# A change to a kernel

A Trainium2 kernel in Tile. Each change is traced through the code before it is run; then its result is given, and at the end why.

## The inputs

From the reference program:

~~~python
D_MODEL = 1024
BATCH = 1
SEQ = 512
DEPTH = 2
CHUNK = 64
Q_BLOCK = 128
N_A_LAYERS = DEPTH // 2
N_B_LAYERS = DEPTH - N_A_LAYERS
CONV_WIDTH = 31
D_FF = 4 * D_MODEL
N_HEADS = 8
QK_NOPE_DIM = 128
QK_ROPE_DIM = 64
QK_HEAD_DIM = QK_NOPE_DIM + QK_ROPE_DIM
V_HEAD_DIM = 128
Q_LORA_RANK = 384
KV_LORA_RANK = 256
ROPE_BASE = 10000.0
RMS_EPS = 1e-6
LN_EPS = 1e-5
kernel_name = "yoco_conformer_conv_mla_hybrid"
_drawn_inputs = setup_inputs
def setup_inputs(seed: int = 0) -> dict:
    key = jax.random.key(seed)
    ks = jax.random.split(key, 40)
    f32 = jnp.float32
    def nrm(k, shape, fan_in):
        return jax.random.normal(k, shape, f32) * (fan_in ** -0.5)
    def gain(k, shape):
        return 1.0 + 0.1 * jax.random.normal(k, shape, f32)
    def bias(k, shape):
        return 0.02 * jax.random.normal(k, shape, f32)
    D = D_MODEL
    return {
        "x": jax.random.normal(ks[0], (BATCH, SEQ, D), f32),
        "mix_pre_g": gain(ks[1], (DEPTH, D)),
        "mix_post_g": gain(ks[2], (DEPTH, D)),
        "ffn_pre_g": gain(ks[3], (DEPTH, D)),
        "ffn_post_g": gain(ks[4], (DEPTH, D)),
        "w_ff1": nrm(ks[5], (DEPTH, D, D_FF), D),
        "w_ff2": nrm(ks[6], (DEPTH, D_FF, D), D_FF),
        "conv_w_pw1": nrm(ks[7], (N_A_LAYERS, D, 2 * D), D),
        "conv_b_pw1": bias(ks[8], (N_A_LAYERS, 2 * D)),
        "conv_w_dw": nrm(ks[9], (N_A_LAYERS, CONV_WIDTH, D), CONV_WIDTH),
        "conv_b_dw": bias(ks[10], (N_A_LAYERS, D)),
        "conv_ln_g": gain(ks[11], (N_A_LAYERS, D)),
        "conv_ln_b": bias(ks[12], (N_A_LAYERS, D)),
        "conv_w_pw2": nrm(ks[13], (N_A_LAYERS, D, D), D),
        "conv_b_pw2": bias(ks[14], (N_A_LAYERS, D)),
        "mla_w_dq": nrm(ks[15], (N_B_LAYERS, D, Q_LORA_RANK), D),
        "mla_q_norm_g": gain(ks[16], (N_B_LAYERS, Q_LORA_RANK)),
        "mla_w_uq": nrm(ks[17], (N_B_LAYERS, Q_LORA_RANK, N_HEADS * QK_HEAD_DIM), Q_LORA_RANK),
        "mla_w_o": nrm(ks[18], (N_B_LAYERS, N_HEADS * V_HEAD_DIM, D), N_HEADS * V_HEAD_DIM),
        "kv_in_g": gain(ks[19], (D,)),
        "kv_w_dkv": nrm(ks[20], (D, KV_LORA_RANK), D),
        "kv_norm_g": gain(ks[21], (KV_LORA_RANK,)),
        "kv_w_kr": nrm(ks[22], (D, QK_ROPE_DIM), D),
        "kv_w_uk": nrm(ks[23], (KV_LORA_RANK, N_HEADS * QK_NOPE_DIM), KV_LORA_RANK),
        "kv_w_uv": nrm(ks[24], (KV_LORA_RANK, N_HEADS * V_HEAD_DIM), KV_LORA_RANK),
    }
def setup_inputs(seed=0):
    import zlib
    import numpy as np
    out = dict(_drawn_inputs(seed))
    spreads = {}
    factors = {'conv_b_pw1': 2.948, 'conv_ln_b': 2.856, 'mla_q_norm_g': 3.893}
    for name, (base, spread) in spreads.items():
        noise = np.random.default_rng([zlib.crc32(name.encode()), seed]).standard_normal(out[name].shape)
        drawn = base * np.exp(spread * noise) if base else spread * noise
        out[name] = __import__('jax').numpy.asarray(drawn.astype(out[name].dtype))
    for name, factor in factors.items():
        out[name] = (out[name] * factor).astype(out[name].dtype)
    return out
~~~

## The kernel

This version passes the check below.

~~~python
from contextlib import ExitStack
import concourse.bass as bass
import concourse.tile as tile
from concourse import mybir
from concourse.masks import make_identity
from concourse._compat import with_exitstack
F32 = mybir.dt.float32
F32R = mybir.dt.float32r
AF = mybir.ActivationFunctionType
ALU = mybir.AluOpType
PSUM = bass.MemoryType.PSUM
P = 128
T = 512
D = 1024
KT = D // P
TAPS = 31
PAD = TAPS - 1
NH = 8
RMS_EPS = 1e-6
LN_EPS = 1e-5
NEG = -1.0e30
FULL = (0, T)
HA = (0, T // 2)
HB = (T // 2, T // 2)
VEC = {}
_n = 0
for _name, _w in (
    ("mix_pre0", 8), ("mix_pre1", 8), ("mix_post0", 8), ("mix_post1", 8),
    ("ffn_pre0", 8), ("ffn_pre1", 8), ("ffn_post0", 8), ("ffn_post1", 8),
    ("b_pw1", 16), ("w_dw", 8 * TAPS), ("b_dw", 8), ("ln_g", 8), ("ln_b", 8),
    ("b_pw2", 8), ("q_g", 3), ("kvin_g", 8), ("kv_g", 2),
):
    VEC[_name] = _n
    _n += _w
NVEC = _n
BLK = {}
_cols = []
def _blk(name, cols=1024):
    BLK[name] = len(_cols)
    _cols.append(cols)
for _c in range(8):
    _blk(("pw1", _c))
    _blk(("pw1", 8 + _c))
for _m in range(8):
    _blk(("pw2", _m))
def _ff(layer):
    for q in range(4):
        for m in range(8):
            _blk(("ff1", layer, q, m))
        for m in range(8):
            _blk(("ff2", layer, q, m))
_ff(0)
for _m in range(2):
    _blk(("dkv", _m))
_blk(("kr",))
for _m in range(3):
    _blk(("dq", _m))
for _p in range(4):
    _blk(("uv", _p), 512)
    _blk(("uqr", _p), 384)
    for _h in (2 * _p, 2 * _p + 1):
        _blk(("ukq", _h), 640)
for _m in range(8):
    _blk(("wo", _m))
_ff(1)
NBLK = len(_cols)
CONV = "VGVVTTTT"
R = 4
NJ = 9
GROUPS = P // 32
T_BLOCKS = [c for c in range(KT) if CONV[c] == "T"]
CW_COLS = GROUPS * NJ * R
NBIG = 47
@with_exitstack
def trunk(ctx: ExitStack, tc: tile.TileContext, xT, wts, vec, rope, cw, out):
    nc = tc.nc
    const = ctx.enter_context(tc.tile_pool(name="const", bufs=1))
    wpool = ctx.enter_context(tc.tile_pool(name="wpool", bufs=1))
    work = ctx.enter_context(tc.tile_pool(name="work", bufs=1))
    ps = ctx.enter_context(tc.tile_pool(name="ps", bufs=1, space=PSUM))
    state = {"dma": 0, "split": 0}
    raws, blocks = {}, {}
    def load_block(i):
        n = _cols[i]
        raw = wpool.tile([P, 1024], F32, tag="raw", name=f"raw{i}", bufs=3)
        nc.sync.dma_start(out=raw[:, :n], in_=wts[i, :, :n])
        raws[i] = raw
    def split_block(i):
        n = _cols[i]
        raw = raws.pop(i)
        hi = wpool.tile([P, 1024], F32R, tag="wh", name=f"wh{i}", bufs=6)
        lo = wpool.tile([P, 1024], F32R, tag="wl", name=f"wl{i}", bufs=6)
        nc.scalar.activation(hi[:, :n], raw[:, :n], AF.Copy)
        nc.vector.tensor_tensor(
            out=lo[:, :n], in0=raw[:, :n], in1=hi[:, :n].bitcast(F32), op=ALU.subtract
        )
        blocks[i] = (hi, lo)
    def weight(key, ahead=2):
        i = BLK[key]
        while state["dma"] < min(NBLK, i + ahead + 3):
            load_block(state["dma"])
            state["dma"] += 1
        while state["split"] < min(NBLK, i + ahead + 1):
            split_block(state["split"])
            state["split"] += 1
        return blocks[i]
    vt = const.tile([P, NVEC], F32, name="vt")
    nc.scalar.dma_start(out=vt, in_=vec)
    def v(name, j):
        o = VEC[name] + j
        return vt[:, o : o + 1]
    h = [const.tile([P, T], F32, name=f"h{k}") for k in range(KT)]
    load_block(0)
    for k in range(4):
        nc.sync.dma_start(out=h[k], in_=xT[k])
    load_block(1)
    for k in range(4, KT):
        nc.sync.dma_start(out=h[k], in_=xT[k])
    state["dma"] = 2
    ident = const.tile([P, P], F32, name="ident")
    make_identity(nc, ident)
    ones = const.tile([P, P], F32, name="ones")
    nc.gpsimd.memset(ones, 1.0)
    cols = {}
    for dim in (D, 384, 256):
        col = const.tile([P, 1], F32, name=f"col{dim}")
        nc.gpsimd.memset(col, 1.0 / dim)
        cols[dim] = col
    meanmat = const.tile([P, P], F32, name="meanmat")
    nc.gpsimd.memset(meanmat, 1.0 / (D - P))
    uid = [0]
    def nm(s):
        uid[0] += 1
        return f"{s}_{uid[0]}"
    def mm_psum():
        return ps.tile([P, T], F32, tag="mm", name=nm("mm"), bufs=6)
    def tmp(tag="tmp", bufs=4):
        return work.tile([P, T], F32, tag=tag, name=nm(tag), bufs=bufs)
    def products(pt, o0, n, nk, w, x, x0):
        for k in range(nk):
            wh, wl = w(k)
            xh, xl = x(k)
            for j, (a, b) in enumerate(((wh, xh), (wh, xl), (wl, xh))):
                nc.tensor.matmul(
                    pt[:, o0 : o0 + n], lhsT=a, rhs=b[:, x0 : x0 + n],
                    start=(k == 0 and j == 0), stop=(k == nk - 1 and j == 2),
                )
    def block_products(key, X, t0, n, nk=KT, ahead=2, base=0):
        hi, lo = weight(key, ahead)
        pt = mm_psum()
        products(
            pt, 0, n, nk,
            lambda k: (hi[:, base + k * P : base + (k + 1) * P], lo[:, base + k * P : base + (k + 1) * P]),
            lambda k: X[k], t0,
        )
        return pt
    def split_scaled(src, g, t0, n, dst):
        hi, lo = dst
        s = slice(t0, t0 + n)
        nc.scalar.activation(hi[:, s], src[:, s], AF.Copy, scale=g)
        nc.vector.scalar_tensor_tensor(
            out=lo[:, s], in0=src[:, s], scalar=g, in1=hi[:, s].bitcast(F32),
            op0=ALU.mult, op1=ALU.subtract,
        )
    def big(name, dt=F32):
        return work.tile([P, T], dt, tag="big", name=nm(name), bufs=NBIG)
    def pair(name):
        return big(f"{name}h", F32R), big(f"{name}l", F32R)
    def add_square(acc, src, s, first, eng):
        if first:
            nc.scalar.activation(acc[:, s], src[:, s], AF.Square)
        else:
            sq = tmp()
            nc.scalar.activation(sq[:, s], src[:, s], AF.Square)
            eng.tensor_tensor(out=acc[:, s], in0=acc[:, s], in1=sq[:, s], op=ALU.add)
    def rsqrt_tiny(st, var, nb):
        i, y, a = (st[:, 4 * j : 4 * j + nb] for j in (1, 2, 3))
        I32 = mybir.dt.int32
        nc.vector.tensor_scalar(
            out=i.bitcast(I32), in0=var.bitcast(I32), scalar1=1, scalar2=None, op0=ALU.logical_shift_right
        )
        nc.vector.tensor_scalar(
            out=y.bitcast(I32), in0=i.bitcast(I32), scalar1=-1.0, scalar2=float(0x5F3759DF), op0=ALU.mult, op1=ALU.add
        )
        for _ in range(4):
            nc.vector.tensor_tensor(out=a, in0=y, in1=y, op=ALU.mult)
            nc.vector.scalar_tensor_tensor(out=a, in0=a, scalar=-0.5, in1=var, op0=ALU.mult, op1=ALU.mult)
            nc.vector.scalar_tensor_tensor(out=y, in0=a, scalar=1.5, in1=y, op0=ALU.add, op1=ALU.mult)
        return y
    def spread(r, t0, n, dst):
        bc = ps.tile([P, T], F32, tag="bc", name=nm("bc"), bufs=2)
        for b in range(n // P):
            dg = work.tile([P, P], F32, tag="dg", name=nm("dg"), bufs=4)
            nc.vector.tensor_scalar(out=dg, in0=ident, scalar1=r[:, b : b + 1], scalar2=None, op0=ALU.mult)
            nc.tensor.matmul(bc[:, b * P : (b + 1) * P], lhsT=ones, rhs=dg, start=True, stop=True)
        nc.scalar.activation(dst[:, t0 : t0 + n], bc[:, :n], AF.Copy)
    def sums(sm, o, src, t0, n, dim):
        for b in range(n // P):
            nc.tensor.matmul(
                sm[:, o + b : o + b + 1], lhsT=src[:, t0 + b * P : t0 + (b + 1) * P], rhs=cols[dim],
                start=True, stop=True,
            )
    def rsqrt_bc(acc, t0, n, dim, eps, dst):
        nb = n // P
        sm = ps.tile([P, 8], F32, tag="bc", name=nm("sm"), bufs=2)
        sums(sm, 0, acc, t0, n, dim)
        st = work.tile([P, 24], F32, tag="stat", name=nm("stat"), bufs=3)
        var = st[:, :nb]
        nc.vector.tensor_scalar(out=var, in0=sm[:, :nb], scalar1=eps, scalar2=None, op0=ALU.add)
        spread(rsqrt_tiny(st, var, nb), t0, n, dst)
    def residual(F, rho, g, t0, n):
        s = slice(t0, t0 + n)
        for m in range(KT):
            t = tmp()
            nc.vector.scalar_tensor_tensor(
                out=t[:, s], in0=F[m][:, s], scalar=v(g, m), in1=rho[:, s], op0=ALU.mult, op1=ALU.mult
            )
            nc.vector.tensor_tensor(out=h[m][:, s], in0=h[m][:, s], in1=t[:, s], op=ALU.add)
            yield m
    def prenorm(X, g, acc, t0, n, m):
        split_scaled(h[m], v(g, m), t0, n, X[m])
        if acc is not None:
            add_square(acc, h[m], slice(t0, t0 + n), m == 0, nc.gpsimd)
    def feed_forward(layer, X, r, F):
        for q in range(4):
            H = [None] * 8
            if q == 0:
                order = [(m, t) for t in (HA, HB) for m in range(4)] + [(m, FULL) for m in range(4, 8)]
            else:
                order = [(m, FULL) for m in range(8)]
            for m, (t0, n) in order:
                pt = block_products(("ff1", layer, q, m), X, t0, n)
                if H[m] is None:
                    H[m] = pair("H")
                s = slice(t0, t0 + n)
                z = tmp()
                nc.vector.scalar_tensor_tensor(
                    out=z[:, s], in0=pt[:, :n], scalar=0.0, in1=r[:, s], op0=ALU.max, op1=ALU.mult
                )
                nc.scalar.activation(H[m][0][:, s], z[:, s], AF.Square)
                zz = tmp()
                nc.gpsimd.tensor_tensor(out=zz[:, s], in0=z[:, s], in1=z[:, s], op=ALU.mult)
                nc.vector.tensor_tensor(
                    out=H[m][1][:, s], in0=zz[:, s], in1=H[m][0][:, s].bitcast(F32), op=ALU.subtract
                )
            if q == 3:
                order = [(m, FULL) for m in range(4)] + [(m, t) for t in (HA, HB) for m in range(4, 8)]
            else:
                order = [(m, FULL) for m in range(8)]
            for m, (t0, n) in order:
                pt = block_products(("ff2", layer, q, m), H, t0, n)
                s = slice(t0, t0 + n)
                if q == 0:
                    nc.scalar.activation(F[m][:, s], pt[:, :n], AF.Copy)
                else:
                    nc.vector.tensor_tensor(out=F[m][:, s], in0=pt[:, :n], in1=F[m][:, s], op=ALU.add)
                if q == 3:
                    yield m, (t0, n)
    def post_norm_groups(gen, F, rho_dst, on_half):
        acc = tmp("acc", 3)
        seen = {HA: 0, HB: 0}
        for m, (t0, n) in gen:
            add_square(acc, F[m], slice(t0, t0 + n), m == 0, nc.gpsimd if m < 6 else nc.vector)
            for t in (HA, HB):
                if (t0, n) == FULL or (t0, n) == t:
                    seen[t] += 1
                    if seen[t] == KT:
                        rsqrt_bc(acc, t[0], t[1], D, RMS_EPS, rho_dst)
                        on_half(t)
    def F_tiles():
        return [big("F") for _ in range(KT)]
    X = [pair("x") for _ in range(KT)]
    r0 = tmp("rbc", 4)
    acc = tmp("acc", 3)
    weight(("pw1", 0), 0)
    for k in range(KT):
        split_scaled(h[k], v("mix_pre0", k), 0, T, X[k])
    for k in range(KT):
        add_square(acc, h[k], slice(0, T), k == 0, nc.gpsimd)
    CO = [None] * KT
    UU = [const.tile([P, GROUPS, T // R + 8], F32, name=f"uu{j}") for j in range(2)]
    for uu in UU:
        nc.gpsimd.memset(uu[:, :, :8], 0.0)
    delta = const.tile([P, 32], F32, name="delta")
    nc.gpsimd.tensor_tensor(out=delta, in0=ident[:, 0:32], in1=ident[:, 32:64], op=ALU.add)
    for j in (2, 3):
        nc.gpsimd.tensor_tensor(out=delta, in0=delta, in1=ident[:, 32 * j : 32 * j + 32], op=ALU.add)
    cwt = const.tile([P, len(T_BLOCKS), CW_COLS], F32, name="cwt")
    nc.scalar.dma_start(out=cwt, in_=cw)
    def taps_vector(c, u):
        a0 = mm_psum()
        a1 = big("ca")
        nc.scalar.activation(a0, u, AF.Identity, scale=w_dw(c, 0), bias=v("b_dw", c))
        nc.gpsimd.memset(a1[:, 0:1], 0.0)
        nc.scalar.activation(a1[:, 1:], u[:, : T - 1], AF.Copy, scale=w_dw(c, 1))
        for d in range(2, TAPS):
            a = (a0, a1)[d % 2]
            nc.vector.scalar_tensor_tensor(
                out=a[:, d:], in0=u[:, : T - d], scalar=w_dw(c, d), in1=a[:, d:], op0=ALU.mult, op1=ALU.add
            )
            yield
        CO[c] = big("co")
        nc.vector.tensor_tensor(out=CO[c], in0=a0, in1=a1, op=ALU.add)
        yield
    def taps_gpsimd(c, u):
        CO[c] = big("co")
        nc.scalar.activation(CO[c], u, AF.Identity, scale=w_dw(c, 0), bias=v("b_dw", c))
        for d in range(1, TAPS):
            pr = big("pr")
            nc.scalar.activation(pr[:, d:], u[:, : T - d], AF.Copy, scale=w_dw(c, d))
            nc.gpsimd.tensor_tensor(out=CO[c][:, d:], in0=CO[c][:, d:], in1=pr[:, d:], op=ALU.add)
            yield
    toeplitz = {}
    def build_toeplitz(n):
        ts = toeplitz[n] = []
        for q in range(GROUPS * NJ // 4):
            w = big("tw")
            ts.append(w)
            nc.gpsimd.tensor_tensor(
                out=w.rearrange("p (a b) -> p a b", b=32),
                in0=delta[:, None, :].to_broadcast([P, 16, 32]),
                in1=cwt[:, n, 16 * q : 16 * q + 16, None].to_broadcast([P, 16, 32]),
                op=ALU.mult,
            )
            yield
    def taps_tensor(c, up):
        n = T_BLOCKS.index(c)
        uu = UU[n % 2]
        M = T // R
        for r in range(R):
            for g in range(GROUPS):
                nc.sync.dma_start(
                    out=uu[32 * r : 32 * r + 32, g, 8:], in_=up[32 * g : 32 * g + 32, r * M : (r + 1) * M]
                )
        pt = mm_psum()
        for g in range(GROUPS):
            for j in range(NJ):
                q = g * NJ + j
                nc.tensor.matmul(
                    pt[:, g * M : (g + 1) * M],
                    lhsT=toeplitz[n][q // 4][:, (q % 4) * P : (q % 4 + 1) * P],
                    rhs=uu[:, g, 8 - j : 8 - j + M],
                    start=(j == 0), stop=(j == NJ - 1),
                )
        vv = big("vv")
        nc.scalar.activation(vv, pt, AF.Copy)
        cp = big("cp")
        for r in range(R):
            for g in range(GROUPS):
                nc.sync.dma_start(
                    out=cp[32 * g : 32 * g + 32, r * M : (r + 1) * M], in_=vv[32 * r : 32 * r + 32, g * M : (g + 1) * M]
                )
        CO[c] = big("co")
        nc.vector.tensor_scalar(
            out=CO[c].rearrange("p (m r) -> p r m", r=R), in0=cp.rearrange("p (r m) -> p r m", r=R),
            scalar1=v("b_dw", c), scalar2=None, op0=ALU.add,
        )
    def w_dw(c, d):
        return v("w_dw", c * TAPS + PAD - d)
    vq, gq, tq = [], [], []
    built = [build_toeplitz(n) for n in range(len(T_BLOCKS))]
    def pump(q, n):
        while q and n:
            n -= 1
            try:
                next(q[0])
            except StopIteration:
                q.pop(0)
    for c in range(KT):
        pa = block_products(("pw1", c), X, 0, T)
        pg = block_products(("pw1", 8 + c), X, 0, T)
        if c == 0:
            rsqrt_bc(acc, 0, T, D, RMS_EPS, r0)
        zg = tmp()
        nc.vector.tensor_tensor(out=zg, in0=pg, in1=r0, op=ALU.mult)
        sg = tmp()
        nc.scalar.activation(sg, zg, AF.Sigmoid, bias=v("b_pw1", 8 + c))
        za = tmp()
        nc.vector.tensor_tensor(out=za, in0=pa, in1=r0, op=ALU.mult)
        u = big("u")
        nat = (lambda a: a) if CONV[c] != "T" else (lambda a: a.rearrange("p (m r) -> p m r", r=R))
        uo = u if CONV[c] != "T" else u.rearrange("p (r m) -> p m r", r=R)
        nc.vector.scalar_tensor_tensor(
            out=uo, in0=nat(za), scalar=v("b_pw1", c), in1=nat(sg), op0=ALU.add, op1=ALU.mult
        )
        if CONV[c] == "V":
            vq.append(taps_vector(c, u))
        elif CONV[c] == "G":
            gq.append(taps_gpsimd(c, u))
        else:
            pump(built, 9 * (1 + T_BLOCKS.index(c)) if T_BLOCKS.index(c) == 0 else 100)
            taps_tensor(c, u)
        pump(vq, 10)
        pump(gq, 5)
        if c >= 2:
            pump(built, 7)
    pump(vq, 1000)
    pump(gq, 1000)
    last = KT - 1
    K = ps.tile([P, T], F32, tag="bc", name="K", bufs=2)
    order = [c for c in range(last) if CONV[c] == "T"] + [c for c in range(last) if CONV[c] != "T"]
    for c in order:
        nc.tensor.matmul(K, lhsT=meanmat, rhs=CO[c], start=(c == order[0]), stop=(c == order[-1]))
    acc = tmp("acc", 3)
    for c in order + [last]:
        nc.vector.tensor_tensor(out=CO[c], in0=CO[c], in1=K, op=ALU.subtract)
        add_square(acc, CO[c], slice(0, T), c == order[0], nc.vector)
    sm = ps.tile([P, 8], F32, tag="bc", name="lnsm", bufs=2)
    sums(sm, 0, CO[last], 0, T, D)
    sums(sm, 4, acc, 0, T, D)
    st = work.tile([P, 24], F32, tag="stat", name="lnstat", bufs=3)
    dl, d2, var = st[:, 16:20], st[:, 20:24], st[:, 0:4]
    nc.vector.tensor_copy(dl, sm[:, 0:4])
    nc.vector.tensor_tensor(out=d2, in0=dl, in1=dl, op=ALU.mult)
    nc.vector.scalar_tensor_tensor(out=var, in0=sm[:, 4:8], scalar=LN_EPS, in1=d2, op0=ALU.add, op1=ALU.subtract)
    rs = rsqrt_tiny(st, var, 4)
    nc.vector.tensor_tensor(out=d2, in0=dl, in1=rs, op=ALU.mult)
    rln, dln = tmp("rbc", 4), tmp("rbc", 4)
    spread(rs, 0, T, rln)
    spread(d2, 0, T, dln)
    Y = [pair("y") for _ in range(KT)]
    for c in range(KT):
        xn = tmp()
        nc.vector.tensor_tensor(out=xn, in0=CO[c], in1=rln, op=ALU.mult)
        nc.vector.tensor_tensor(out=xn, in0=xn, in1=dln, op=ALU.subtract)
        y = tmp()
        nc.scalar.activation(y, xn, AF.Silu, scale=v("ln_g", c), bias=v("ln_b", c))
        nc.scalar.activation(Y[c][0], y, AF.Copy)
        nc.vector.tensor_tensor(out=Y[c][1], in0=y, in1=Y[c][0].bitcast(F32), op=ALU.subtract)
    SKEW = [(m, FULL) for m in range(4)] + [(m, t) for t in (HA, HB) for m in range(4, 8)]
    def pw2(MF):
        for m, (t0, n) in SKEW:
            pt = block_products(("pw2", m), Y, t0, n)
            nc.scalar.activation(MF[m][:, t0 : t0 + n], pt[:, :n], AF.Identity, bias=v("b_pw2", m))
            yield m, (t0, n)
    def mixer_out(layer, gen):
        MF = F_tiles()
        rho, accn, rn = tmp("rbc", 4), tmp("acc", 3), tmp("rbc", 4)
        Xn = [pair("x") for _ in range(KT)]
        def on_half(t):
            for m in residual(MF, rho, f"mix_post{layer}", *t):
                prenorm(Xn, f"ffn_pre{layer}", accn, *t, m)
            rsqrt_bc(accn, *t, D, RMS_EPS, rn)
        post_norm_groups(gen(MF), MF, rho, on_half)
        return Xn, rn
    Xn, rn = mixer_out(0, pw2)
    F = F_tiles()
    rho, accn, r1 = tmp("rbc", 4), tmp("acc", 3), tmp("rbc", 4)
    XK = [pair("x") for _ in range(KT)]
    XQ = [pair("xq") for _ in range(KT)]
    def on_half(t):
        for m in residual(F, rho, "ffn_post0", *t):
            prenorm(XK, "kvin_g", accn, *t, m)
        rsqrt_bc(accn, *t, D, RMS_EPS, r1)
        for m in range(KT):
            prenorm(XQ, "mix_pre1", None, *t, m)
    post_norm_groups(feed_forward(0, Xn, rn, F), F, rho, on_half)
    CKV = [pair("ckv") for _ in range(2)]
    CQ = [pair("cq") for _ in range(3)]
    KR = pair("kr")
    def latent(name, raw, Xs, g, dst, t, dim):
        t0, n = t
        s = slice(t0, t0 + n)
        acc = tmp("acc", 3)
        for m, a in enumerate(raw):
            pt = block_products((name, m), Xs, t0, n, ahead=0)
            nc.vector.tensor_tensor(out=a[:, s], in0=pt[:, :n], in1=r1[:, s], op=ALU.mult)
            add_square(acc, a, s, m == 0, nc.vector)
        rl = tmp("rbc", 4)
        rsqrt_bc(acc, t0, n, dim, RMS_EPS, rl)
        for m, a in enumerate(raw):
            nc.vector.tensor_tensor(out=a[:, s], in0=a[:, s], in1=rl[:, s], op=ALU.mult)
            split_scaled(a, v(g, m), t0, n, dst[m])
    rope_c, rope_s = big("ropec"), big("ropes")
    nc.gpsimd.dma_start(out=rope_c, in_=rope[:, 0, :])
    nc.gpsimd.dma_start(out=rope_s, in_=rope[:, 1, :])
    masks = [big("mask") for _ in range(2)]
    for i in range(2):
        o = T - 256 + P * i
        nc.gpsimd.memset(masks[i], 0.0)
        nc.gpsimd.memset(masks[i][0:64, o + 64 :], NEG)
        if i == 0:
            nc.gpsimd.memset(masks[i][64:128, o + 128 :], NEG)
    def rotate(src, s, dst):
        b = big("rsw")
        for j in (0, 64):
            for x, y in ((j, j + 32), (j + 32, j)):
                nc.sync.dma_start(out=b[x : x + 32, s], in_=src[y : y + 32, s])
        nc.gpsimd.tensor_tensor(out=b[:, s], in0=b[:, s], in1=rope_s[:, s], op=ALU.mult)
        nc.gpsimd.tensor_tensor(out=src[:, s], in0=src[:, s], in1=rope_c[:, s], op=ALU.mult)
        nc.gpsimd.tensor_tensor(out=src[:, s], in0=src[:, s], in1=b[:, s], op=ALU.add)
        split(src, s, dst)
    def split(src, s, dst, d=None):
        d = s if d is None else d
        nc.scalar.activation(dst[0][:, d], src[:, s], AF.Copy)
        nc.vector.tensor_tensor(
            out=dst[1][:, d], in0=src[:, s], in1=dst[0][:, d].bitcast(F32), op=ALU.subtract
        )
    rawkv, rawq, rawkr = [big("rkv") for _ in range(2)], [big("rq") for _ in range(3)], big("rkr")
    for t in (HA, HB):
        s = slice(t[0], t[0] + t[1])
        latent("dkv", rawkv, XK, "kv_g", CKV, t, 256)
        pt = block_products(("kr",), XK, *t, ahead=0)
        nc.vector.tensor_tensor(out=rawkr[:, s], in0=pt[:, : t[1]], in1=r1[:, s], op=ALU.mult)
        rotate(rawkr, s, KR)
        latent("dq", rawq, XQ, "q_g", CQ, t, 384)
    O = [pair("o") for _ in range(KT)]
    scale = float(192**-0.5)
    ALL = slice(0, T)
    V, QR, KN, QN, PN = {}, {}, {}, {}, {}
    def values(pr):
        hi, lo = weight(("uv", pr))
        V[pr] = [pair("v") for _ in range(2)]
        for tb in range(4):
            pt = mm_psum()
            ts = slice(tb * P, (tb + 1) * P)
            for k in range(2):
                ws = slice(k * 256, (k + 1) * 256)
                for j, (a, b) in enumerate(((CKV[k][0], hi), (CKV[k][0], lo), (CKV[k][1], hi))):
                    nc.tensor.matmul(
                        pt[:, :256], lhsT=a[:, ts], rhs=b[:, ws],
                        start=(k == 0 and j == 0), stop=(k == 1 and j == 2),
                    )
            split(pt, slice(0, 256), V[pr][tb // 2], slice(256 * (tb % 2), 256 * (tb % 2) + 256))
    def rotary(pr):
        raw = big("rq")
        nc.scalar.activation(raw, block_products(("uqr", pr), CQ, 0, T, nk=3), AF.Copy)
        QR[pr] = pair("qr")
        rotate(raw, ALL, QR[pr])
    def nope(hd):
        KN[hd], QN[hd] = pair("kn"), pair("qn")
        for dst, base, nk, src in ((KN[hd], 0, 2, CKV), (QN[hd], 256, 3, CQ)):
            split(block_products(("ukq", hd), src, 0, T, nk=nk, base=base), ALL, dst)
    def scores(hd, half):
        nkey = 256 * (half + 1)
        ks = slice(0, nkey)
        rs = slice(64 * (hd % 2), 64 * (hd % 2) + 64)
        PN[hd, half] = []
        kn, qn, qr = KN[hd], QN[hd], QR[hd // 2]
        for i2 in range(2):
            i = 2 * half + i2
            qs = slice(i * P, (i + 1) * P)
            sc = mm_psum()
            seq = [(qn[a][:, qs], kn[b][:, ks]) for a, b in ((0, 0), (0, 1), (1, 0))]
            seq += [(qr[a][rs, qs], KR[b][rs, ks]) for a, b in ((0, 0), (0, 1), (1, 0))]
            for j, (a, b) in enumerate(seq):
                nc.tensor.matmul(sc[:, ks], lhsT=a, rhs=b, start=(j == 0), stop=(j == 5))
            st = work.tile([P, 4], F32, tag="ast", name=nm("ast"), bufs=8)
            S = big("s")
            nc.vector.tensor_tensor_reduce(
                out=S[:, ks], in0=sc[:, ks], in1=masks[i2][:, T - nkey :], scale=-scale, scalar=-NEG,
                op0=ALU.add, op1=ALU.min, accum_out=st[:, 0:1],
            )
            nc.scalar.activation(S[:, ks], S[:, ks], AF.Exp, scale=-1.0, bias=st[:, 0:1], accum_out=st[:, 2:3])
            nc.vector.reciprocal(out=st[:, 3:4], in_=st[:, 2:3])
            nc.vector.tensor_scalar(out=S[:, ks], in0=S[:, ks], scalar1=st[:, 3:4], scalar2=None, op0=ALU.mult)
            PN[hd, half].append(S)
    def attend(hd, half):
        nj = 2 * (half + 1)
        Pn = PN.pop((hd, half))
        po = mm_psum()
        for jj in range(nj // 2):
            tr = ps.tile([P, T], F32, tag="bc", name=nm("tr"), bufs=2)
            for j2 in range(2):
                j = 2 * jj + j2
                for i2 in range(2):
                    o = j2 * 256 + i2 * P
                    nc.tensor.transpose(tr[:, o : o + P], Pn[i2][:, j * P : (j + 1) * P], ident)
            PT = pair("pt")
            split(tr, ALL, PT)
            for j2 in range(2):
                j = 2 * jj + j2
                vo = 256 * j2 + 128 * (hd % 2)
                for e, (a, b) in enumerate(((0, 0), (0, 1), (1, 0))):
                    nc.tensor.matmul(
                        po[:, :256], lhsT=V[hd // 2][jj][a][:, vo : vo + P], rhs=PT[b][:, j2 * 256 : j2 * 256 + 256],
                        start=(j == 0 and e == 0), stop=(j == nj - 1 and e == 2),
                    )
        split(po, slice(0, 256), O[hd], slice(half * 256, half * 256 + 256))
    units = [(hd, half) for hd in range(NH) for half in range(2)]
    values(0)
    rotary(0)
    nope(0)
    scores(*units[0])
    scores(*units[1])
    for n, (hd, half) in enumerate(units):
        if half == 0 and hd + 1 < NH:
            if hd % 2:
                values((hd + 1) // 2)
                rotary((hd + 1) // 2)
            nope(hd + 1)
        if n + 2 < len(units):
            scores(*units[n + 2])
        attend(hd, half)
    def wo(MF):
        for m, (t0, n) in SKEW:
            pt = block_products(("wo", m), O, t0, n)
            nc.scalar.activation(MF[m][:, t0 : t0 + n], pt[:, :n], AF.Copy)
            yield m, (t0, n)
    Xn, rn = mixer_out(1, wo)
    F = F_tiles()
    rho = tmp("rbc", 4)
    def finish(t):
        s = slice(t[0], t[0] + t[1])
        for m in residual(F, rho, "ffn_post1", *t):
            nc.sync.dma_start(out=out[m, :, s], in_=h[m][:, s])
    post_norm_groups(feed_forward(1, Xn, rn, F), F, rho, finish)
def _tiles(w, cols):
    import numpy as np
    w = w[:, cols]
    k = w.shape[0] // P
    return np.ascontiguousarray(w.reshape(k, P, -1).transpose(1, 0, 2)).reshape(P, -1)
def _layout(i):
    import numpy as np
    wts = np.zeros((NBLK, P, 1024), np.float32)
    def put(key, *parts):
        a = np.concatenate(parts, axis=1)
        wts[BLK[key], :, : a.shape[1]] = a
    def m128(m):
        return slice(m * P, (m + 1) * P)
    for m in range(16):
        put(("pw1", m), _tiles(i["conv_w_pw1"][0], m128(m)))
    for m in range(8):
        put(("pw2", m), _tiles(i["conv_w_pw2"][0], m128(m)))
        put(("wo", m), _tiles(i["mla_w_o"][0], m128(m)))
    for layer in range(2):
        for q in range(4):
            for m in range(8):
                put(("ff1", layer, q, m), _tiles(i["w_ff1"][layer], m128(q * 8 + m)))
                put(("ff2", layer, q, m), _tiles(i["w_ff2"][layer][q * D : (q + 1) * D], m128(m)))
    for m in range(2):
        put(("dkv", m), _tiles(i["kv_w_dkv"], m128(m)))
    for m in range(3):
        put(("dq", m), _tiles(i["mla_w_dq"][0], m128(m)))
    put(("kr",), _tiles(np.concatenate([i["kv_w_kr"]] * 2, axis=1), slice(None)))
    uq = i["mla_w_uq"][0].reshape(384, NH, 192)
    for p in range(4):
        put(("uv", p), _tiles(i["kv_w_uv"], slice(256 * p, 256 * (p + 1))))
        rot = np.concatenate([uq[:, 2 * p, 128:], uq[:, 2 * p + 1, 128:]], axis=1)
        put(("uqr", p), _tiles(rot, slice(None)))
    for hd in range(NH):
        put(
            ("ukq", hd),
            _tiles(i["kv_w_uk"], m128(hd)),
            _tiles(np.ascontiguousarray(uq[:, hd, :128]), slice(None)),
        )
    vec = np.zeros((P, NVEC), np.float32)
    def vput(name, a):
        a = np.asarray(a).reshape(-1, P).T
        vec[:, VEC[name] : VEC[name] + a.shape[1]] = a
    for layer in range(2):
        for key, name in (
            ("mix_pre", "mix_pre_g"), ("mix_post", "mix_post_g"), ("ffn_pre", "ffn_pre_g"), ("ffn_post", "ffn_post_g"),
        ):
            vput(f"{key}{layer}", i[name][layer])
    vput("b_pw1", i["conv_b_pw1"][0])
    vec[:, VEC["w_dw"] : VEC["w_dw"] + KT * TAPS] = (
        i["conv_w_dw"][0].reshape(TAPS, KT, P).transpose(2, 1, 0).reshape(P, KT * TAPS)
    )
    vput("b_dw", i["conv_b_dw"][0])
    vput("ln_g", i["conv_ln_g"][0])
    vput("ln_b", i["conv_ln_b"][0])
    vput("b_pw2", i["conv_b_pw2"][0])
    vput("q_g", i["mla_q_norm_g"][0])
    vput("kvin_g", i["kv_in_g"])
    vput("kv_g", i["kv_norm_g"])
    f = np.float32
    inv = f(1.0) / np.power(f(10000.0), np.arange(0, 64, 2, dtype=f) / f(64)).astype(f)
    ang = (np.arange(T, dtype=f)[:, None] * inv[None, :]).astype(f)
    cos, sin = np.cos(ang).T.astype(f), np.sin(ang).T.astype(f)
    rope = np.stack(
        [np.concatenate([cos] * 4, axis=0), np.concatenate([-sin, sin] * 2, axis=0)], axis=1
    )
    cw = np.zeros((R, 32, len(T_BLOCKS), GROUPS, NJ, R), np.float32)
    w_dw = i["conv_w_dw"][0]
    for n, c in enumerate(T_BLOCKS):
        for g in range(GROUPS):
            ch = slice(c * P + 32 * g, c * P + 32 * g + 32)
            for r in range(R):
                for j in range(NJ):
                    for r2 in range(R):
                        back = R * j + r2 - r
                        if 0 <= back < TAPS:
                            cw[r, :, n, g, j, r2] = w_dw[PAD - back, ch]
    xT = np.ascontiguousarray(i["x"][0].T).reshape(KT, P, T)
    return {
        "xT": xT, "wts": wts, "vec": vec, "rope": np.ascontiguousarray(rope),
        "cw": cw.reshape(P, len(T_BLOCKS), CW_COLS),
    }
def kernel(**inputs):
    import numpy as np
    import concourse.bacc as bacc
    from concourse.bass_utils import run_bass_kernel_spmd
    arrays = _layout({k: np.asarray(a) for k, a in inputs.items()})
    nc = bacc.Bacc("TRN2", target_bir_lowering=False, num_devices=1)
    args = [
        nc.dram_tensor(n, a.shape, mybir.dt.from_np(a.dtype), kind="ExternalInput").ap()
        for n, a in arrays.items()
    ]
    o = nc.dram_tensor("out", (KT, P, T), F32, kind="ExternalOutput").ap()
    with tile.TileContext(nc) as tc:
        trunk(tc, *args, o)
    r = run_bass_kernel_spmd(nc, [arrays], core_ids=[0])
    return np.ascontiguousarray(r.results[0]["out"].reshape(D, T).T).reshape(1, T, D)
~~~

## The check

Each version is built for the chip and then run in the instruction-level simulator with its race detector on. The run must end, and the outputs must be finite and agree with the reference within bounds. A version can fail by a data race, a semaphore race, a deadlock, NaN or inf, wrong values, a read of memory that it has not written, or a refusal by the build. The simulator fills memory that was never written with NaN and refuses most reads of bytes that still belong to an earlier tile. Tile gives a tile its slot at its first write; tiles of one tag take their slots in the order in which the code first writes them, while other ready work may be reordered; a deadlock over slots is found when the kernel is built. The race detector takes semaphore waits and drains, with what follows from them, as order. Queue order serves between TensorE's matmuls and transposes, except in the row-tile case below; on another engine it does not order a compute instruction's write after an earlier compute instruction's read, whatever the distance. It also counts as data races, when nothing orders them, two engines on one PSUM bank and 32-partition quadrant, reads included; two matmuls from different row tiles of one tiling mode into one bank and quadrant; and two Pool instructions in which different Q7 cores both read or both write the same 16 partitions, the cores being counted from each operand's start partition. A wait on an engine's compute instruction covers its earlier compute instructions. Most reads of SBUF or PSUM bytes last written under another tensor's name are refused, padding included.

## Change 1, to the kernel above

~~~diff
--- before.py
+++ after.py
@@ -32,6 +32,8 @@
 ):
     VEC[_name] = _n
     _n += _w
+VEC["b_dw_t"] = _n
+_n += KT * P // 32
 NVEC = _n
 BLK = {}
 _cols = []
@@ -64,7 +66,7 @@
     _blk(("wo", _m))
 _ff(1)
 NBLK = len(_cols)
-CONV = "VGVVTTTT"
+CONV = "GVVVTTTT"
 R = 4
 NJ = 9
 GROUPS = P // 32
@@ -78,6 +80,7 @@
     wpool = ctx.enter_context(tc.tile_pool(name="wpool", bufs=1))
     work = ctx.enter_context(tc.tile_pool(name="work", bufs=1))
     ps = ctx.enter_context(tc.tile_pool(name="ps", bufs=1, space=PSUM))
+    dram = ctx.enter_context(tc.tile_pool(name="dram", bufs=1, space=bass.MemoryType.DRAM))
     state = {"dma": 0, "split": 0}
     raws, blocks = {}, {}
     def load_block(i):
@@ -327,11 +330,12 @@
         n = T_BLOCKS.index(c)
         uu = UU[n % 2]
         M = T // R
+        dr = dram.tile([P, R, M], F32, tag="dr", name=nm("dr"), bufs=2)
+        nc.sync.dma_start(out=dr.rearrange("p r m -> p (r m)"), in_=up)
         for r in range(R):
-            for g in range(GROUPS):
-                nc.sync.dma_start(
-                    out=uu[32 * r : 32 * r + 32, g, 8:], in_=up[32 * g : 32 * g + 32, r * M : (r + 1) * M]
-                )
+            nc.sync.dma_start(
+                out=uu[32 * r : 32 * r + 32, :, 8:], in_=dr[:, r, :].rearrange("(g c) m -> c g m", g=GROUPS)
+            )
         pt = mm_psum()
         for g in range(GROUPS):
             for j in range(NJ):
@@ -342,22 +346,19 @@
                     rhs=uu[:, g, 8 - j : 8 - j + M],
                     start=(j == 0), stop=(j == NJ - 1),
                 )
-        vv = big("vv")
-        nc.scalar.activation(vv, pt, AF.Copy)
-        cp = big("cp")
+        CO[c] = big("co")
         for r in range(R):
             for g in range(GROUPS):
-                nc.sync.dma_start(
-                    out=cp[32 * g : 32 * g + 32, r * M : (r + 1) * M], in_=vv[32 * r : 32 * r + 32, g * M : (g + 1) * M]
-                )
-        CO[c] = big("co")
-        nc.vector.tensor_scalar(
-            out=CO[c].rearrange("p (m r) -> p r m", r=R), in0=cp.rearrange("p (r m) -> p r m", r=R),
-            scalar1=v("b_dw", c), scalar2=None, op0=ALU.add,
-        )
+                rows = slice(32 * r, 32 * r + 32)
+                dst = CO[c].rearrange("p (m r) -> p r m", r=R)[32 * g : 32 * g + 32, r, :]
+                src, bias = pt[rows, g * M : (g + 1) * M], v("b_dw_t", c * GROUPS + g)[rows]
+                if (r + g) % 2:
+                    nc.scalar.activation(dst, src, AF.Identity, bias=bias)
+                else:
+                    nc.vector.tensor_scalar(out=dst, in0=src, scalar1=bias, scalar2=None, op0=ALU.add)
     def w_dw(c, d):
         return v("w_dw", c * TAPS + PAD - d)
-    vq, gq, tq = [], [], []
+    vq, gq = [], []
     built = [build_toeplitz(n) for n in range(len(T_BLOCKS))]
     def pump(q, n):
         while q and n:
@@ -366,6 +367,7 @@
                 next(q[0])
             except StopIteration:
                 q.pop(0)
+    pump(built, 12)
     for c in range(KT):
         pa = block_products(("pw1", c), X, 0, T)
         pg = block_products(("pw1", 8 + c), X, 0, T)
@@ -388,12 +390,13 @@
         elif CONV[c] == "G":
             gq.append(taps_gpsimd(c, u))
         else:
-            pump(built, 9 * (1 + T_BLOCKS.index(c)) if T_BLOCKS.index(c) == 0 else 100)
+            while T_BLOCKS.index(c) not in toeplitz or len(toeplitz[T_BLOCKS.index(c)]) < GROUPS * NJ // 4:
+                pump(built, 1)
             taps_tensor(c, u)
-        pump(vq, 10)
+        weight(("pw1", 8 + c), 4)
+        pump(vq, 11 if c < 4 else 17)
         pump(gq, 5)
-        if c >= 2:
-            pump(built, 7)
+        pump(built, 4)
     pump(vq, 1000)
     pump(gq, 1000)
     last = KT - 1
@@ -658,6 +661,7 @@
         i["conv_w_dw"][0].reshape(TAPS, KT, P).transpose(2, 1, 0).reshape(P, KT * TAPS)
     )
     vput("b_dw", i["conv_b_dw"][0])
+    vec[:, VEC["b_dw_t"] :] = np.tile(i["conv_b_dw"][0].reshape(-1, 32).T, (R, 1))
     vput("ln_g", i["conv_ln_g"][0])
     vput("ln_b", i["conv_ln_b"][0])
     vput("b_pw2", i["conv_b_pw2"][0])
~~~

### Trace

1. The hunks in order.
 - `VEC["b_dw_t"]` adds 32 columns to `vt`.
 - `CONV` becomes "GVVVTTTT": block 0 goes to GpSimd, blocks 1 to 3 to VectorE, blocks 4 to 7 to TensorE.
 - A DRAM pool is added, with tag "dr" and two buffers.
 - In `taps_tensor`, input goes u → `dr` → `uu` in 1 + 4 DMAs. The `vv` and `cp` tiles vanish, and 16 small ScalarE/VectorE instructions read `pt` and write `CO[c]`.
 - `pump(built, 12)` now precedes the loop. In the loop the T branch pumps only until its own table is full, `weight(("pw1", 8 + c), 4)` is added, `vq` gets 11 or 17 steps and `built` gets 4 at every c.
 - `_layout` fills the new columns.

2. Bias columns. `KT * P // 32` is 32, and `reshape(-1, 32).T` is [32, 32], tiled four times to [128, 32]. Column c*4+g at partition 32r+i holds b[128c+32g+i], which is the channel of output partition 32g+i. `vt` is loaded whole from `vec`, so the bytes are written before the first read. The values are right.

3. The DRAM bounce. A T block's u is laid out as (r m), so `dr[p, r, m]` equals u[p, r*128+m]. `dr[:, r, :].rearrange("(g c) m -> c g m")` gives [32, 4, 128], and the destination `uu[32r:32r+32, :, 8:]` is also [32, 4, 128]. Partitions come from dim 0 on the SBUF side. The Trainium skill says two DMAs on one queue are not ordered, so the read of `dr` needs the write's completion semaphore. `dr` is a pool tile, and Tile generates that wait from its access history.

4. The drain of `pt`. For r=0, g=0 VectorE reads partitions 0-31, columns 0-127; for r=0, g=1 ScalarE reads the same quadrant and bank. Is that a bank collision? The Trainium skill's PSUM page says reads against reads collide too, but Tile serializes a same-bank pair of two engines within one tensor, and `pt` is one tile. Each instruction has one PSUM tensor input; the bias starts in the same quadrant as the source, and the output is fp32 SBUF starting at 32g. The (m r) scatter covers all 512 columns of all four row groups, so CO is fully written.

5. The weight call. At c=1, i=3 and ahead=4: dma rises from 8 to 10 and split from 6 to 8. Raws 6, 7, 8 and 9 are named before split 6, with three "raw" buffers. Raw 9 must await split 6, which needs only raw 6 and a "wh"/"wl" slot. Blocks 4, 5 and 6 are live beyond the current two, within six slots, so split 6 is ready work and this does not lock. The opening of the passing loop likewise names raws 1 to 4 before split 1.

6. Tag "big" has 47 slots, and the pumping has moved many first writes. The count follows code order.
 - X: 8 pairs = 16, all read by every `block_products(("pw1", …), X…)` up to c=7.
 - A table has `GROUPS * NJ // 4` = 9 tiles, and its generator takes 10 calls including the StopIteration.
 - `pump(built, 12)`: table 0 has 9, one call stops, table 1 has 2. Held: 27.

7. Trips 0 to 2.
 - c=0: u0, CO0, pr for d=1..5 (transient), 4 tw (table 1 has 6). Held: 16+15+u0+CO0 = 33.
 - c=1: u1, ca1, 11 calls of block 1; GpSimd d to 10; 3 tw and one stop. Held: 16+18+u0+u1+CO0+ca1 = 38.
 - c=2: u2; block 1 reaches call 22; GpSimd d to 15; table 2 has 4. Held: 43.

8. Trip c=3. u3 makes 44. `pump(vq, 11)`: block 1 needs calls 23 to 30, the thirtieth writing CO1, after which u1 and ca1 are free; one call stops; two calls start block 2, writing ca2. GpSimd reaches d=20. Then `pump(built, 4)` takes table 2 to 8 tiles. Total `built` calls are 12+16 = 28 = 10+10+8, which gives 26 tw.
 Nominal tiles: X 16, tw 26, u0, u2, u3, CO0, CO1, ca2 = 48, one over.

9. Can reordering relieve that excess? Block 2's taps d=4..30 read u2, its accumulator in PSUM and ca2, and write no new "big" tile. They may run early, so u2 can be released. The eighth tw of table 2 then takes the last slot. Held now: 16+26+u0+u3+CO0+CO1+ca2 = exactly 47.

10. The next first write of the tag is u4, from `u = big("u")` at c=4. Which of the 47 can end first?
 - tw of table 0: last read by the matmuls of `taps_tensor(4)`, whose `uu` comes from u4 through `dr`. Blocked by u4. Tables 1 and 2 belong to blocks 5 and 6, later still.
 - X: read by pa5 onward. pa5 is a "mm" tile, first written after pt4 in tag order, and pt4 needs u4. Blocked.
 - u0: GpSimd taps d=21..30 each need a new `pr`, a "big" tile after u4. Blocked.
 - CO0 and CO1: read by the mean matmuls and LayerNorm after the loop. CO0 also needs those `pr` tiles.
 - u3: block 3's generator starts at c=5, with its `mm_psum()` tile after pt4 and its `ca` after u4. Blocked.
 - ca2: its last reader is the add into CO2, whose slot comes after u4. Blocked.
 No slot can come free, so u4 waits for ever.

11. Is this count too strict for the passing version? There, u4 arrived with tables of 9+4 = 13: X 16, tw 13, u1, u3, CO0, CO1, ca2 = 34, so it fitted. At c=5 the nominal count with table 3 reaches 50, but pt5's matmuls need no new "big" tile once u5 exists, so the 9 tiles of table 1 and u5 can go early. The same rules therefore admit that version and stop this one: table 0's readers now sit behind u4 itself.

12. The `while` loop in the T branch adds nothing at c=4, since table 0 is full, and removes nothing either. Values, bias and collision checks closed in steps 2 to 4. The slot cycle holds on every schedule, since first writes of a tag follow code order, and it is met at build time before any data moves. The forecast is a deadlock over the "big" slots at u4, with 47 held and the 48th wanted.

Verdict before the run: it deadlocks (chance of passing: 6 in 100).

### Result

The version deadlocked.

~~~text
DeadlockException: Deadlock detected!
Tile wh16_1133 (needed by I-1135, InstActivation from kernel.py::96) is waiting for a slot of tag 'wh' of pool 'wpool' (bufs=6); all of that tag's slots are held by wh10_621, wh11_625, wh12_790, wh13_794, wh14_958, wh15_962.
Tile raw19_1131 (needed by I-1132, InstDMACopy from kernel.py::89) is waiting for a slot of tag 'raw' of pool 'wpool' (bufs=3); all of that tag's slots are held by raw16_954, raw17_956, raw18_1129.
Tile u_114_724 (needed by I-725, InstTensorScalarPtr from kernel.py::385) is waiting for a slot of tag 'big' of pool 'work' (bufs=47); all of that tag's slots are held by ca_99_639, co_50_323, co_97_636, tw_105_660, tw_106_662, tw_107_664, tw_108_666, tw_26_178, tw_27_180, tw_28_182, tw_29_184, tw_30_186, tw_31_188, tw_32_190, tw_33_192, tw_34_194, tw_35_196, tw_36_198, tw_56_340, tw_57_342, tw_58_344, tw_59_346, tw_73_449, tw_74_451, tw_75_453, tw_87_551, tw_88_553, tw_89_555, tw_90_557, u_49_309, u_96_615, xh_11_116, xh_13_118, xh_15_120, xh_1_106, xh_3_108, xh_5_110, xh_7_112, xh_9_114, xl_ [cut]
If the tiles on a line above must be live at the same time, raise bufs= for their tag or give some of them another tag.
  line 705, in kernel: with tile.TileContext(nc) as tc:
~~~

## Trying a fix

Steps 8 to 10 found this. `u_114` is u4; the visible holders include 26 `tw`, `u_49`, `u_96`, `co_50`, `co_97` and `ca_99`; the list is cut at `xl_`. `wh16` and `raw19` wait downstream. `pump(built, 4)` must build fewer tables before u4.

~~~diff
--- before.py
+++ after.py
@@ -397,5 +397,5 @@
         pump(vq, 11 if c < 4 else 17)
         pump(gq, 5)
-        pump(built, 4)
+        pump(built, 2)
     pump(vq, 1000)
     pump(gq, 1000)
~~~

Before u4 the table calls become 12 + 8 = 20, so 18 `tw` instead of 26. With X, u0, u2, u3, CO0, CO1 and ca2 that is 40; u4 and CO4 make 42 of 47, leaving room for `pr`. Table 0 then goes after block 4. The `while` loop completes tables 2 and 3 at c=6 and c=7, after earlier tables can leave. The remaining risk is a fault in the new PSUM drain or DRAM bounce, which the deadlock hid. Chance of passing: 87 in 100.

The patched version passed the check.

The run confirms that `pump(built, 2)` cures the fault for the check; the patched version was not run on a chip. It does not measure the forecast's 40 or 42 tiles. The patch gives up part of the building ahead, while tables 0 and 1 still stand before u4: five tiles of table 2 and eight of table 3 now come in the `while` loop at c=6 and c=7. Lowering `pump(built, 12)` was another place to mend.

## Why change 1 failed

The deciding rule is the one stated with the check: tiles of one tag are first written in the order in which the code writes them, so a tile that holds a slot until a later first write cannot make room for it. The earlier kernel was protected by `if c >= 2:` over `pump(built, 7)`: two trips made 14 calls, and only 13 table tiles stood before u4.

On a chip. The build stops while the instructions are being ordered, so no program exists and nothing reaches a chip.

The trace in hindsight. The trace's forecast was right, by the true cause. Steps 8 to 10 decided it, and the message bears them out, with u2 absent from the printed holders.

Step 11 is off by one: "the nominal count with table 3 reaches 50". Counted as in step 8, u2 is still live, since 50 `vq` calls are block 0's 30, one stop and 19 of block 2. So 16 X + 27 tw + u1, u2, u3, u5, CO0, CO1, CO4, ca2 = 51. Its 34 at u4 also leaves out u2, and counted as in step 8 it is 35. The same step says that the readers of table 0 "now" sit behind u4. They sat behind u4 in the passing version too, since its `taps_tensor(4)` also reads u4. What changed is how many slots are held when u4 comes. The conclusion that one version fits and the other does not stands.

Step 5 holds: the 'wh' and 'raw' waits sit downstream of the 'big' one, and the patched version passed with `weight(("pw1", 8 + c), 4)` unchanged. The deadlock alone settled nothing in steps 2 to 4; the patched version keeps those lines, and its pass agrees with them.

To carry over. When a change moves first writes of a shared slot tag earlier, count the tag at each later first write, and for every holder ask whether its last reader needs that very write or a tile that comes after it.
